# A change to a kernel

A Trainium2 kernel in Tile. Each change is traced through the code before it is run; then its result is given, and at the end why.

## The inputs

From the reference program:

~~~python
D_MODEL = 1024
BATCH = 1
SEQ = 2048
DEPTH = 1
FOURIER_WIDTH = D_MODEL // 2
FOURIER_GROUPS = 4
FOURIER_GROUP_CH = FOURIER_WIDTH // FOURIER_GROUPS
SSM_WIDTH = D_MODEL // 2
SSM_GROUP_CH = 16
SSM_GROUPS = SSM_WIDTH // SSM_GROUP_CH
SSM_STATE = 64
DT_MIN = 1e-3
DT_MAX = 1e-1
N_BRANCHES = 2
IN_WIDTH = FOURIER_WIDTH + SSM_WIDTH + N_BRANCHES * D_MODEL
MOE_GROUPS = 8
EXPERTS_PER_GROUP = 8
N_EXPERTS = MOE_GROUPS * EXPERTS_PER_GROUP
MOE_TOP_K = 2
D_EXPERT = D_MODEL // 2
MOE_BLOCK = 128
RMS_EPS = 1e-6
kernel_name = "hybrid_fnet_s5_hiermoe_encoder_block"
_drawn_inputs = setup_inputs
def setup_inputs(seed: int = 0) -> dict:
    key = jax.random.key(seed)
    ks = jax.random.split(key, 24)
    f32 = jnp.float32
    def nrm(k, shape, scale):
        return jax.random.normal(k, shape, f32) * scale
    S, F, D = SSM_WIDTH, FOURIER_WIDTH, D_MODEL
    G, N, C = SSM_GROUPS, SSM_STATE, SSM_GROUP_CH
    n_idx = jnp.arange(N, dtype=f32)
    return {
        'x': nrm(ks[0], (BATCH, SEQ, D), 1.0),
        'mix_norm_g': 1.0 + nrm(ks[1], (DEPTH, D), 0.02),
        'w_in': nrm(ks[2], (DEPTH, D, IN_WIDTH), D ** -0.5),
        'w_fourier_out': nrm(ks[3], (DEPTH, F, D), F ** -0.5),
        'ssm_A_re': -0.5 + nrm(ks[4], (DEPTH, 2, G, N), 0.01),
        'ssm_A_im': math.pi * n_idx + nrm(ks[5], (DEPTH, 2, G, N), 0.01),
        'ssm_log_dt': jax.random.uniform(ks[6], (DEPTH, 2, G), f32, math.log(DT_MIN), math.log(DT_MAX)),
        'ssm_B_re': nrm(ks[7], (DEPTH, 2, G, N, C), (2 * C) ** -0.5),
        'ssm_B_im': nrm(ks[8], (DEPTH, 2, G, N, C), (2 * C) ** -0.5),
        'ssm_C_re': nrm(ks[9], (DEPTH, 2, G, C, N), N ** -0.5),
        'ssm_C_im': nrm(ks[10], (DEPTH, 2, G, C, N), N ** -0.5),
        'ssm_D': nrm(ks[11], (DEPTH, S), 1.0),
        'ssm_w_glu': nrm(ks[12], (DEPTH, S, S), S ** -0.5),
        'w_ssm_out': nrm(ks[13], (DEPTH, S, D), S ** -0.5),
        'w_out': nrm(ks[14], (DEPTH, D, D), D ** -0.5),
        'ffn_norm_g': 1.0 + nrm(ks[15], (DEPTH, D), 0.02),
        'router_group_w': nrm(ks[16], (DEPTH, D, MOE_GROUPS), D ** -0.5),
        'router_group_b': nrm(ks[17], (DEPTH, MOE_GROUPS), 0.01),
        'router_expert_w': nrm(ks[18], (DEPTH, D, N_EXPERTS), D ** -0.5),
        'router_expert_b': nrm(ks[19], (DEPTH, N_EXPERTS), 0.01),
        'expert_w_gate': nrm(ks[20], (DEPTH, N_EXPERTS, D, D_EXPERT), D ** -0.5),
        'expert_w_up': nrm(ks[21], (DEPTH, N_EXPERTS, D, D_EXPERT), D ** -0.5),
        'expert_w_down': nrm(ks[22], (DEPTH, N_EXPERTS, D_EXPERT, D), D_EXPERT ** -0.5),
        'final_norm_g': 1.0 + nrm(ks[23], (D,), 0.02),
    }
def setup_inputs(seed=0):
    import zlib
    import numpy as np
    out = dict(_drawn_inputs(seed))
    spreads = {}
    factors = {'mix_norm_g': 3.353,
     'ssm_A_re': 64.0,
     'router_group_b': 37.183,
     'router_expert_b': 21.602,
     'final_norm_g': 8.453,
     'ssm_B_re': 2.814,
     'ssm_B_im': 2.72,
     'ssm_C_re': 2.7,
     'ssm_C_im': 2.8,
     'ffn_norm_g': 4.885}
    for name, (base, spread) in spreads.items():
        noise = np.random.default_rng([zlib.crc32(name.encode()), seed]).standard_normal(out[name].shape)
        drawn = base * np.exp(spread * noise) if base else spread * noise
        out[name] = __import__('jax').numpy.asarray(drawn.astype(out[name].dtype))
    for name, factor in factors.items():
        out[name] = (out[name] * factor).astype(out[name].dtype)
    return out
~~~

## The kernel

This version passes the check below. Parts that the changes do not touch are left out, as marked.

~~~python
import math
from contextlib import ExitStack
import numpy as np
import concourse.bass as bass
import concourse.tile as tile
from concourse import mybir
from concourse.masks import make_identity
F32 = mybir.dt.float32
F32R = mybir.dt.float32r
I32 = mybir.dt.int32
AF = mybir.ActivationFunctionType
OP = mybir.AluOpType
PSUM = bass.MemoryType.PSUM
DRAM = bass.MemoryType.DRAM
P = 128
T = 2048
D = 1024
KD = 8
EPS = 1e-6
class Pair:
    def __init__(self, h, l):
        self.h, self.l = h, l
    def __getitem__(self, key):
        return Pair(self.h[key], self.l[key])
class K:
    def __init__(self, ctx, tc, ins, out, dbg=None):
        self.ctx, self.tc, self.nc = ctx, tc, tc.nc
        self.i, self.out, self.dbg = ins, out, dbg or {}
    def pair(self, pool, shape, tag, bufs=None):
        kw = {} if bufs is None else {"bufs": bufs}
        h = pool.tile(shape, F32R, name=tag + "_h", tag=tag + "_h", **kw)
        l = pool.tile(shape, F32R, name=tag + "_l", tag=tag + "_l", **kw)
        return Pair(h, l)
    def split(self, dst, src):
        nc = self.nc
        nc.scalar.copy(dst.h, src)
        nc.vector.tensor_tensor(out=dst.l, in0=src, in1=dst.h.bitcast(F32), op=OP.subtract)
    def mm3(self, out, a, b, start, stop):
        mm = self.nc.tensor.matmul
        mm(out, a.h, b.h, start=start, stop=False)
        mm(out, a.h, b.l, start=False, stop=False)
        mm(out, a.l, b.h, start=False, stop=stop)
    def rsqrt_mean(self, pool, ss, n, tag):
        nc = self.nc
        v = pool.tile([P, n], F32, name=tag + "v", tag=tag + "v")
        y = pool.tile([P, n], F32, name=tag + "y", tag=tag + "y")
        t = pool.tile([P, n], F32, name=tag + "t", tag=tag + "t")
        nc.vector.tensor_scalar(v, ss, 1.0 / D, EPS, op0=OP.mult, op1=OP.add)
        nc.gpsimd.tensor_tensor(out=y, in0=v, in1=self.mhalf[:, :n], op=OP.pow)
        nc.vector.tensor_tensor(out=t, in0=y, in1=y, op=OP.mult)
        nc.vector.tensor_tensor(out=t, in0=t, in1=v, op=OP.mult)
        nc.vector.tensor_scalar(t, t, -0.5, 1.5, op0=OP.mult, op1=OP.add)
        nc.vector.tensor_tensor(out=y, in0=y, in1=t, op=OP.mult)
        return y
    def consts(self):
        nc, tc = self.nc, self.tc
        cp = self.cp = self.ctx.enter_context(tc.tile_pool(name="const", bufs=1))
        self.ident = cp.tile([P, P], F32, name="ident")
        make_identity(nc, self.ident)
        self.mhalf = cp.tile([P, 8], F32, name="mhalf")
        nc.vector.memset(self.mhalf, -0.5)
        self.dr = self.ctx.enter_context(tc.tile_pool(name="dr", bufs=1, space=DRAM))
        self.x2 = self.dr.tile([T, D], F32, name="x2")
    def stage_a(self):
        nc, tc, i = self.nc, self.tc, self.i
        dr = self.dr
        self.hT = [dr.tile([P, KD, T], F32, name="hTh"), dr.tile([P, KD, T], F32, name="hTl")]
        self.zs = dr.tile([32, 16, 16, P], F32, name="zs")
        self.ab_cx = ExitStack()
        abp = self.ab_cx.enter_context(tc.tile_pool(name="abp", bufs=1, side="left"))
        self.A = self.pair(abp, [P, 8, 260], "A")
        self.B = self.pair(abp, [P, 8, 256], "B")
        self.Am = self.pair(abp, [1, 260], "Am")
        with ExitStack() as cx, tc.using_default_side("right"):
            wp = cx.enter_context(tc.tile_pool(name="a_w", bufs=1))
            ld = cx.enter_context(tc.tile_pool(name="a_ld", bufs=3))
            p2 = cx.enter_context(tc.tile_pool(name="a_p2", bufs=2))
            p1 = cx.enter_context(tc.tile_pool(name="a_p1", bufs=1))
            ptr = cx.enter_context(tc.tile_pool(name="a_ptr", bufs=3, space=PSUM))
            pzs = cx.enter_context(tc.tile_pool(name="a_pzs", bufs=2, space=PSUM))
            pzf = cx.enter_context(tc.tile_pool(name="a_pzf", bufs=3, space=PSUM))
            g1 = p1.tile([P, D], F32, name="g1")
            nc.sync.dma_start(g1, i["mix_norm_g"].broadcast_to([P, D]))
            def load_pair(p):
                x = ld.tile([P, 2, D], F32, name="x", tag="ld")
                nc.sync.dma_start(x, i["x"][:, 2 * p : 2 * p + 2, :])
                return x
            def front(p, x):
                ss = p2.tile([P, 2], F32, name="ss")
                junk = p2.tile([P, D], F32, name="junk", tag="tmp")
# ... lines 91 to 96 left out
                sd = [p2.tile([P, KD, P], F32, name=n, tag="tmp") for n in ("s_raw", "d_raw")]
                for kk in range(4):
                    pt = ptr.tile([P, 2, 2, P], F32, name="pt")
# ... lines 100 to 104 left out
                    fb = p2.tile([P, 2, P], F32, name="fb")
# ... lines 106 to 108 left out
                S = self.pair(p2, [P, KD, P], "S")
# ... lines 110 to 117 left out
            for c in range(2):
                raw = ld.tile([P, 4, 512], F32, name="raw", tag="ld")
                nc.scalar.dma_start(raw, i["w_s"][:, 4 * c : 4 * c + 4, :])
                self.split(ws[:, 4 * c : 4 * c + 4], raw)
            cs = p1.tile([P, P], F32, name="cs")
# ... lines 123 to 127 left out
            def fold():
                for c in range(2):
                    raw = ld.tile([P, 4, 512], F32, name="rawf", tag="ld")
                    nc.scalar.dma_start(raw, i["w_f"][:, :, 512 * c : 512 * c + 512])
                    for k in range(4):
                        pf = pzf.tile([P, 4, P], F32, name="pf", tag="pzf")
# ... lines 134 to 143 left out
            def mms(p, hp, S, Dd):
                for m2 in range(2):
                    pz = pzs.tile([P, 2, 2 * P], F32, name="pz")
# ... lines 147 to 150 left out
                    z = p2.tile([P, 2, 2, P], F32, name="z")
# ... lines 152 to 167 left out
                pa = pzf.tile([P, 260], F32, name="pa", tag="pzf")
# ... lines 169 to 171 left out
                pb = pzf.tile([P, 256], F32, name="pb", tag="pzf")
# ... lines 173 to 175 left out
                if p == 0:
                    pm = pzf.tile([P, 260], F32, name="pm", tag="pzf")
# ... lines 178 to 186 left out
    def stage_f(self):
        nc, tc, i, dr = self.nc, self.tc, self.i, self.dr
        self.yf = dr.tile([P, KD, T], F32, name="yf")
        rx = self.f_cx = ExitStack()
        zp = rx.enter_context(tc.tile_pool(name="f_z", bufs=1, side="right"))
        p2 = rx.enter_context(tc.tile_pool(name="f_p2", bufs=2, side="right"))
        ps1 = rx.enter_context(tc.tile_pool(name="f_ps1", bufs=1, space=PSUM))
        ps2 = rx.enter_context(tc.tile_pool(name="f_ps2", bufs=2, space=PSUM))
        ZH = zp.tile([P, 4, 1026], F32R, name="ZH")
        ZL = zp.tile([P, 4, 1026], F32R, name="ZL")
        Z = Pair(ZH, ZL)
        ZN = zp.tile([96, 1026], F32R, name="ZN")
        nc.gpsimd.memset(ZN.bitcast(F32), 0.0)
        W = self.pair(zp, [P, 4, D], "W")
        WN = zp.tile([96, D], F32R, name="WN")
        nc.gpsimd.memset(WN.bitcast(F32), 0.0)
        with ExitStack() as cx:
            tp = cx.enter_context(tc.tile_pool(name="f_tab", bufs=1, side="left"))
            ld = cx.enter_context(tc.tile_pool(name="f_ld", bufs=2, side="left"))
            odd_r = tp.tile([1, 258], F32, name="odd_r")
            odd = tp.tile([1, 258], F32R, name="odd")
            nc.sync.dma_start(odd_r, i["t_odd"])
            nc.scalar.copy(odd, odd_r)
            def table(trig):
                te = self.pair(tp, [P, 4, 258], "te" + trig)
                to = self.pair(tp, [P, 4, 512], "to" + trig)
                for src, dst, n in (("t_e" + trig, te, 258), ("t_o" + trig, to, 512)):
                    for h in range(2):
                        raw = ld.tile([P, 2, n], F32, name="raw_t", tag="raw")
                        nc.sync.dma_start(raw, i[src][:, 2 * h : 2 * h + 2])
                        self.split(dst[:, 2 * h : 2 * h + 2], raw)
                return te, to
            tabs = {"c": table("c"), "s": table("s")}
            def dft(src, m, trig, cols, am=None):
                te, to = tabs[trig]
                ee = ps1.tile([P, 258], F32, name="ee", tag="ee", bufs=2)
                eo = ps1.tile([P, 258], F32, name="eo", tag="eo")
                oo = ps2.tile([P, 512], F32, name="oo", tag="oo")
# ... lines 225 to 233 left out
                E = p2.tile([P, 514], F32, name="E")
                z = p2.tile([P, 1026], F32, name="z")
                es = p2.tile([P, 258], F32, name="es")
                nc.scalar.copy(es[:m], ee[:m])
                tt = nc.vector.tensor_tensor
                def pm(out, a, b, plus):
                    if plus or trig == "c":
                        tt(out=out, in0=a, in1=b, op=OP.add if plus else OP.subtract)
                    else:
                        tt(out=out, in0=b, in1=a, op=OP.subtract)
# ... lines 244 to 276 left out
            for t, op in ((0, OP.add), (1, OP.subtract)):
                for h in range(2):
                    a = ld.tile([P, D], F32, name="wfo_a", tag="raw")
                    b = ld.tile([P, D], F32, name="wfo_b", tag="raw2")
# ... lines 281 to 284 left out
            wn = ld.tile([4, D], F32, name="wn", tag="raw")
# ... lines 286 to 289 left out
        for fb in range(KD):
            fs = slice(fb * P, (fb + 1) * P)
            for h in range(2):
                hs = slice(512 * h, 512 * h + 512)
                pp = ps1.tile([P, 512], F32, name="pp", tag="ee", bufs=2)
                qq = ps2.tile([P, 512], F32, name="qq", tag="oo")
# ... lines 296 to 300 left out
                pc = p2.tile([P, 4, P], F32, name="pc", tag="E")
                nc.scalar.copy(pc, pp.rearrange("p (q c) -> p q c", q=4))
                yt = p2.tile([P, 4, 2, P], F32, name="yt", tag="z")
# ... lines 304 to 307 left out
        row = zp.tile([2, D], F32, name="row")
        for h in range(2):
            hs = slice(512 * h, 512 * h + 512)
            pr = ps1.tile([2, 512], F32, name="pr", tag="eo")
# ... lines 312 to 318 left out
    def cmul(self, eng, o, a, b, t):
        tt = eng.tensor_tensor
        tt(out=t[0], in0=a[0], in1=b[0], op=OP.mult)
        tt(out=t[1], in0=a[1], in1=b[1], op=OP.mult)
        tt(out=o[0], in0=t[0], in1=t[1], op=OP.subtract)
        tt(out=t[0], in0=a[0], in1=b[1], op=OP.mult)
        tt(out=t[1], in0=a[1], in1=b[0], op=OP.mult)
        tt(out=o[1], in0=t[0], in1=t[1], op=OP.add)
    def round_to_int(self, x):
        ts = self.nc.vector.tensor_scalar
        ts(x, x, 12582912.0, None, op0=OP.add)
        ts(x, x, 12582912.0, None, op0=OP.subtract)
    def horner(self, out, x, coef):
        nc = self.nc
        nc.vector.tensor_scalar(out, x, coef[0], coef[1], op0=OP.mult, op1=OP.add)
        for c in coef[2:]:
            nc.vector.tensor_tensor(out=out, in0=out, in1=x, op=OP.mult)
            nc.vector.tensor_scalar(out, out, c, None, op0=OP.add)
    def exp(self, pool, x, n, tag):
        nc = self.nc
        k, r, o = (pool.tile([P, n], F32, name=tag + q) for q in "kro")
        e = pool.tile([P, n], I32, name=tag + "e")
# ... lines 341 to 351 left out
    def cos_sin(self, pool, th, n, co, si):
        nc = self.nc
        k, r, r2, q, c, s, t = (pool.tile([P, n], F32, name="cs_" + v) for v in ("k", "r", "r2", "q", "c", "s", "t"))
# ... lines 355 to 380 left out
    def ssm_setup(self, sp):
        nc, tc, i = self.nc, self.tc, self.i
        G = 32
        new = lambda n, shape: sp.tile([P] + shape, F32, name=n)
# ... lines 385 to 392 left out
        with ExitStack() as cx:
            tp = cx.enter_context(tc.tile_pool(name="s_tmp", bufs=1, side="right"))
            V = nc.vector
            tt, ts = V.tensor_tensor, V.tensor_scalar
            t = lambda n, shape=[G]: tp.tile([P] + shape, F32, name=n)
# ... lines 398 to 452 left out
            for lvl in range(2):
                R = self.rot[lvl]
# ... lines 455 to 468 left out
    def stage_s(self):
        nc, tc, i, dr = self.nc, self.tc, self.i, self.dr
        V, GP, A = nc.vector, nc.gpsimd, nc.scalar
        G, CG = 32, 4
        self.yg = dr.tile([32, 16, 16, P], F32, name="yg")
        cx = self.s_cx = ExitStack()
        rp = lambda n, b: cx.enter_context(tc.tile_pool(name=n, bufs=b, side="right"))
        sp = rp("s_sp", 1)
        self.ssm_setup(sp)
        p1, p2, p3 = rp("s_p1", 1), rp("s_p2", 2), rp("s_p3", 3)
        pss = cx.enter_context(tc.tile_pool(name="s_pss", bufs=2, space=PSUM))
        psy = cx.enter_context(tc.tile_pool(name="s_psy", bufs=1, space=PSUM))
        psk = cx.enter_context(tc.tile_pool(name="s_psk", bufs=1, space=PSUM))
        fl, bl = slice(0, 64), slice(64, 128)
        nbb = p1.tile([P, G, 16], F32, name="nbb")
        V.tensor_scalar(nbb, self.bb[1], -1.0, None, op0=OP.mult)
        dd = p1.tile([16, G, 16], F32, name="dd")
        nc.sync.dma_start(dd, i["s_d"].broadcast_to([16, 512]).rearrange("p (g o) -> p g o", o=16))
        V.tensor_tensor(out=dd, in0=dd, in1=self.ident[0:16, 0:16].unsqueeze(1).to_broadcast([16, G, 16]), op=OP.mult)
        hs = [p1.tile([P, 2, 2, 257], F32, name=f"hs{q}") for q in range(2)]
        bp = [[p1.tile([P, CG, 48], F32, name=f"bp{q}{r}") for r in range(2)] for q in range(2)]
# ... lines 490 to 493 left out
        def prep(ch):
            gs = slice(CG * ch, CG * ch + CG)
            t4 = [p1.tile([P, CG, 256], F32, name=f"t4{q}") for q in range(2)]
# ... lines 497 to 500 left out
            win = tuple(p1.tile([P, CG, 8, 16], F32, name=f"win{q}") for q in range(2))
            self.cmul(GP, win, per(self.pw_w, 16), bch(self.bb), tw)
            cy = tuple(p2.tile([P, CG, 8, 16], F32, name=f"cy{q}") for q in range(2))
            self.cmul(GP, cy, per(self.pw_c, 16), bch(self.cc), tw)
            tab = tuple(p2.tile([P, CG, 256], F32, name=f"tab{q}") for q in range(2))
# ... lines 506 to 508 left out
            winT = p1.tile([P, 2, CG, P], F32, name="winT")
            for q in range(2):
                pk = psk.tile([P, CG, P], F32, name="pw", tag="pk")
# ... lines 512 to 518 left out
            kx = p1.tile([48, CG, P], F32, name="kx")
            for h in range(2):
                pk = psk.tile([48, 2, 144], F32, name="pkk", tag="pk")
# ... lines 522 to 531 left out
            kd = dr.tile([16, CG, 240], F32, name=f"kd{ch}")
            nc.sync.dma_start(kd[:, :, 112:240], kx[0:16])
            nc.sync.dma_start(kd[:, :, 0:112], kx[32:48, :, 0:112])
            toep = p2.tile([P, CG, P], F32, name="toep")
# ... lines 536 to 538 left out
        def load_u(ch):
            u = p2.tile([P, CG, 2, P], F32, name="u")
            src = self.zs[CG * ch : CG * ch + CG].rearrange("g (h s) i c -> (s i) (g h) c", h=2)
            nc.sync.dma_start(u.rearrange("p g h c -> p (g h) c"), src)
            return u
        def main(ch, pr, u):
            winT, cy, tab, toep = pr
            yg = p1.tile([P, CG, 2, P], F32, name="ygt")
            y0 = p1.tile([16, CG, 2, P], F32, name="y0")
            for h in range(2):
                sx = p2.tile([P, 2, 2, 256], F32, name="sx")
                for g in range(2):
                    gg = 2 * h + g
                    ps = pss.tile([P, 2, 256], F32, name="ps")
# ... lines 553 to 557 left out
                m1 = p1.tile([P, 2, 2, 256], F32, name="m1")
                m2 = p1.tile([P, 2, 2, 256], F32, name="m2")
# ... lines 560 to 576 left out
                py = psy.tile([P, 2, 256], F32, name="py")
# ... lines 578 to 583 left out
                ga = p1.tile([P, 2, 256], F32, name="ga")
                gb = p1.tile([P, 2, 256], F32, name="gb")
# ... lines 586 to 606 left out
        for ch in range(nch):
            nx = (prep(ch + 1), load_u(ch + 1)) if ch + 1 < nch else None
            main(ch, *st)
            st = nx
    def stage_g(self):
        nc, tc, i, dr = self.nc, self.tc, self.i, self.dr
        self.mf = dr.tile([P, KD, T], F32, name="mf")
        self.gt = dr.tile([P, KD, T], F32, name="gt")
        with ExitStack() as cx:
            lp = lambda n, b: cx.enter_context(tc.tile_pool(name=n, bufs=b, side="left"))
            hp, p2 = lp("g_h", 1), lp("g_p2", 2)
            pg = cx.enter_context(tc.tile_pool(name="g_ps", bufs=2, space=PSUM))
            for half in range(2):
                cs = slice(1024 * half, 1024 * half + 1024)
                h = []
                for k in range(KD):
                    hk = self.pair(hp, [P, 1024], f"hk{k}")
                    nc.sync.dma_start(hk.h.bitcast(F32), self.hT[0][:, k, cs])
                    nc.sync.dma_start(hk.l.bitcast(F32), self.hT[1][:, k, cs])
                    h.append(hk)
                for mb in range(16):
                    w = self.pair(p2, [P, KD, P], "wg")
                    for k in range(0, KD, 4):
                        raw = p2.tile([P, 4, P], F32, name="wg_raw")
                        nc.sync.dma_start(raw, i["w_g"][mb, :, k : k + 4])
                        self.split(w[:, k : k + 4], raw)
                    for b in range(2):
                        c0 = 1024 * half + 512 * b
                        ps = pg.tile([P, 512], F32, name="pg")
                        for k in range(KD):
                            self.mm3(ps, w[:, k], h[k][:, 512 * b : 512 * b + 512], k == 0, k == KD - 1)
                        t = p2.tile([P, 512], F32, name="gt_t")
                        nc.scalar.activation(t, ps, AF.Tanh, scale=0.5)
                        if mb < 8:
                            y = p2.tile([P, 512], F32, name="gt_y", bufs=1)
                            nc.sync.dma_start(y, self.yf[:, mb, c0 : c0 + 512])
                            nc.vector.scalar_tensor_tensor(t, t, 1.0, y, op0=OP.add, op1=OP.mult)
                        dst = self.mf if mb < 8 else self.gt
                        nc.sync.dma_start(dst[:, mb % 8, c0 : c0 + 512], t)
    def stage_m(self):
        nc, tc, i, dr = self.nc, self.tc, self.i, self.dr
        V, A = nc.vector, nc.scalar
        self.route_setup()
        with ExitStack() as cx:
            lp = lambda n, b: cx.enter_context(tc.tile_pool(name=n, bufs=b, side="left"))
            wp = lp("m_w", 1)
            pm = cx.enter_context(tc.tile_pool(name="m_ps", bufs=3, space=PSUM))
            po = cx.enter_context(tc.tile_pool(name="m_po", bufs=2, space=PSUM))
            pt = self.pt = cx.enter_context(tc.tile_pool(name="m_pt", bufs=2, space=PSUM))
            def weights(name, kd, n):
                w = self.pair(wp, [P, kd, n], name)
                for k in range(0, kd, 2):
                    raw = rw_p.tile([P, 2, n], F32, name="raw_" + name, tag="raw")
                    nc.sync.dma_start(raw, i[name][:, k : k + 2])
                    self.split(w[:, k : k + 2], raw)
                return w
            rx = ExitStack()
            rw_p = rx.enter_context(tc.tile_pool(name="m_raw", bufs=3, side="left"))
            wglu = weights("w_glu", 4, 512)
            wso = weights("w_so", 4, D)
            wo = weights("w_out", 8, D)
            rw = wp.tile([P, KD, 72], F32, name="rw")
            nc.sync.dma_start(rw, i["w_r"])
            rb = wp.tile([P, 72], F32, name="rb")
            nc.sync.dma_start(rb, i["b_r"].broadcast_to([P, 72]))
            g2 = wp.tile([P, D], F32, name="g2")
            nc.sync.dma_start(g2, i["ffn_norm_g"].broadcast_to([P, D]))
            rx.close()
            p1, p2 = lp("m_p1", 1), lp("m_p2", 2)
            slot = [0, 8] + [0] * 14
            for t in range(1, 8):
                slot[2 * t] = t
                slot[17 - 2 * t] = 8 + t
            def glu(b):
                yr = p2.tile([P, 4, 256], F32, name="yr")
                for t in range(2):
                    for k in range(4):
                        nc.sync.dma_start(yr[:, k, t * P : t * P + P], self.yg[8 * k : 8 * k + 8, slot[2 * b + t]])
                yp = self.pair(p1, [P, 4, 256], "yp")
                self.split(yp, yr)
                y2 = self.pair(p1, [P, 4, 256], "y2")
                for m in range(4):
                    ps = pm.tile([P, 256], F32, name="pglu", tag="pm")
                    for k in range(4):
                        self.mm3(ps, wglu[:, k, m * P : m * P + P], yp[:, k], k == 0, k == 3)
                    t = p2.tile([P, 256], F32, name="tglu", tag="t512")
                    A.activation(t, ps, AF.Tanh, scale=0.25)
                    V.scalar_tensor_tensor(yr[:, m], t, 1.0, yr[:, m], op0=OP.add, op1=OP.mult)
                    self.split(y2[:, m], yr[:, m])
                return y2
            def merge(b, y2):
                mg = self.pair(p2, [P, KD, 256], "mg")
                bs = slice(256 * b, 256 * b + 256)
                for fb in range(KD):
                    f = p2.tile([P, 256], F32, name="mf_l")
                    nc.sync.dma_start(f, self.mf[:, fb, bs])
                    g = p2.tile([P, 256], F32, name="gt_l")
                    nc.sync.dma_start(g, self.gt[:, fb, bs])
                    ps = pm.tile([P, 256], F32, name="pso", tag="pm")
                    for k in range(4):
                        self.mm3(ps, wso[:, k, fb * P : fb * P + P], y2[:, k], k == 0, k == 3)
                    V.scalar_tensor_tensor(g, g, 1.0, ps, op0=OP.add, op1=OP.mult)
                    V.scalar_tensor_tensor(g, f, 4.0, g, op0=OP.mult, op1=OP.add)
                    self.split(mg[:, fb], g)
                return mg
            def out_tile(t, mg):
                tt = t % 2
                x = p2.tile([P, D], F32, name="x_l")
                nc.sync.dma_start(x, i["x"][:, t])
                for h in range(2):
                    ps = po.tile([P, 512], F32, name="po")
                    for k in range(KD):
                        self.mm3(ps, mg[:, k, tt * P : tt * P + P], wo[:, k, 512 * h : 512 * h + 512], k == 0, k == KD - 1)
                    hs = slice(512 * h, 512 * h + 512)
                    V.scalar_tensor_tensor(x[:, hs], ps, 0.125, x[:, hs], op0=OP.mult, op1=OP.add)
                nc.sync.dma_start(self.x2[t * P : t * P + P], x)
                hn = p2.tile([P, D], F32, name="hn")
                ss = p2.tile([P, 1], F32, name="ss2")
# ... lines 725 to 727 left out
                hT = p2.tile([P, KD, P], F32, name="hnT", bufs=1)
                for kk in range(2):
                    ptt = pt.tile([P, 4, P], F32, name="ptt", tag="pt")
# ... lines 731 to 733 left out
                pl = pt.tile([P, 72], F32, name="pl", tag="pt")
                for k in range(KD):
                    nc.tensor.matmul(pl, hT[:, k], rw[:, k], start=k == 0, stop=k == KD - 1)
                lg = p2.tile([P, 72], F32, name="lg")
# ... lines 738 to 744 left out
    def route_setup(self):
        nc, tc, i, dr = self.nc, self.tc, self.i, self.dr
        rp = self.rp = self.ctx.enter_context(tc.tile_pool(name="route", bufs=1, side="right"))
        self.tab = dr.tile([T * 64, 4], F32, name="tab")
        self.y01 = dr.tile([2 * T, D], F32, name="y01")
        self.tri = rp.tile([P, P], F32, name="tri")
        nc.sync.dma_start(self.tri, i["c_tri"])
        self.ones = rp.tile([P, P], F32, name="ones")
        nc.vector.memset(self.ones, 1.0)
        self.w8 = rp.tile([P, 8], F32, name="w8")
        nc.sync.dma_start(self.w8, i["c_w8"].broadcast_to([P, 8]))
        self.iota = rp.tile([P, 64], F32, name="iota")
        nc.sync.dma_start(self.iota, i["c_iota"].broadcast_to([P, 64]))
        idf = rp.tile([P, 16, 2, 2], F32, name="idf")
        nc.sync.dma_start(idf, i["c_ids"])
        self.ids = rp.tile([P, 16, 2, 2], I32, name="ids")
        nc.vector.tensor_copy(self.ids, idf)
        self.msum = rp.tile([P, 64], F32, name="msum")
        nc.vector.memset(self.msum, 0.0)
        with tc.tile_pool(name="route_e", bufs=1, side="right") as ep:
            emp = ep.tile([P, P, 4], F32, name="emp")
            nc.vector.memset(emp, 0.0)
            nc.vector.memset(emp[:, :, 0:2].bitcast(I32), 1 << 20)
            ev = self.tab.rearrange("(a p b) f -> a p (b f)", p=P, b=P)
            for a in range(T * 64 // P // P):
                nc.sync.dma_start(ev[a], emp.rearrange("p b f -> p (b f)"))
        self.rp2 = self.ctx.enter_context(tc.tile_pool(name="route2", bufs=2, side="right"))
    def route(self, t, lg, inv):
        nc, V = self.nc, self.nc.vector
        rp = self.rp2
        new = lambda n, *sh: rp.tile([P, *sh], F32, name="r_" + n)
        ts, tt, stt = V.tensor_scalar, V.tensor_tensor, V.scalar_tensor_tensor
        X = mybir.AxisListType.X
# ... lines 778 to 780 left out
        def first_max(out, vals, m):
            V.tensor_reduce(out=m, in_=vals, axis=X, op=OP.max)
            stt(code, vals, m, self.w8, op0=OP.is_equal, op1=OP.mult)
            V.tensor_reduce(out=cm, in_=code, axis=X, op=OP.max)
            ts(out, code, cm, None, op0=OP.is_equal)
        first_max(oh[:, 0], gl, mx[:, 0:1])
        ts(mx[:, 3:4], mx[:, 0:1], -0.5, None, op0=OP.mult)
        th, den, pg = new("th", 8), new("den", 8), new("pg", 1)
        nc.scalar.activation(th, gl, AF.Tanh, bias=mx[:, 3:4], scale=0.5)
        ts(den, th, -1.0, 1.0, op0=OP.mult, op1=OP.add)
        V.reciprocal(den, den)
        stt(th, th, 1.0, den, op0=OP.add, op1=OP.mult)
        V.tensor_reduce(out=pg, in_=th, axis=X, op=OP.add)
        V.reciprocal(pg, pg)
        sel, es = new("sel", 8, 8), new("es", 8)
        tt(out=sel, in0=el, in1=oh[:, 0].unsqueeze(2).to_broadcast([P, 8, 8]), op=OP.mult)
        V.tensor_reduce(out=es, in_=sel.rearrange("p g e -> p e g"), axis=X, op=OP.add)
        first_max(oh[:, 1], es, mx[:, 1:2])
        stt(es, oh[:, 1], -1e30, es, op0=OP.mult, op1=OP.add)
        first_max(oh[:, 2], es, mx[:, 2:3])
        d, td = new("d", 1), new("td", 1)
        tt(out=d, in0=mx[:, 1:2], in1=mx[:, 2:3], op=OP.subtract)
        nc.scalar.activation(td, d, AF.Tanh, scale=0.5)
        ts(pg, pg, 0.25, None, op0=OP.mult)
        ent = rp.tile([P, 2, 4], F32, name="r_ent")
        nc.vector.tensor_copy(ent[:, :, 0:2].bitcast(I32), self.ids[:, t])
        for k, sg in ((0, 1.0), (1, -1.0)):
            stt(d, td, sg, pg, op0=OP.mult, op1=OP.mult)
            tt(out=ent[:, k, 2:3], in0=pg, in1=d, op=OP.add)
            V.tensor_copy(ent[:, k, 3:4], inv)
        oe = new("oe", 2, 8, 8)
        for k in range(2):
            tt(out=oe[:, k], in0=oh[:, 0].unsqueeze(2).to_broadcast([P, 8, 8]), in1=oh[:, 1 + k].unsqueeze(1).to_broadcast([P, 8, 8]), op=OP.mult)
        of = oe.rearrange("p k g e -> p k (g e)")
        m = new("m", 64)
        tt(out=m, in0=of[:, 0], in1=of[:, 1], op=OP.add)
        pr = self.pt.tile([P, 64], F32, name="pr", tag="pt")
        nc.tensor.matmul(pr, self.tri, m, start=True, stop=False)
        nc.tensor.matmul(pr, self.ones, self.msum, start=False, stop=True)
        comb, sl = new("comb", 64), new("sl", 2)
        stt(comb, pr, 64.0, self.iota, op0=OP.mult, op1=OP.add)
        for k in range(2):
            tt(out=sel.rearrange("p g e -> p (g e)"), in0=of[:, k], in1=comb, op=OP.mult)
            V.tensor_reduce(out=sl[:, k : k + 1], in_=sel.rearrange("p g e -> p (g e)"), axis=X, op=OP.add)
        si = rp.tile([P, 2], I32, name="r_si")
        V.tensor_copy(si, sl)
        tt(out=self.msum, in0=self.msum, in1=m, op=OP.add)
        for k in range(2):
            nc.gpsimd.indirect_dma_start(
                out=self.tab, out_offset=bass.IndirectOffsetOnAxis(ap=si[:, k : k + 1], axis=0), in_=ent[:, k], in_offset=None)
    def stage_e(self):
        nc, tc, i = self.nc, self.tc, self.i
        V, A, GP = nc.vector, nc.scalar, nc.gpsimd
        cx = ExitStack()
        lp = lambda n, b: cx.enter_context(tc.tile_pool(name=n, bufs=b, side="left"))
        p1, p2, rawp, wp = lp("e_p1", 1), lp("e_p2", 2), lp("e_raw", 6), lp("e_w", 4)
        pt = cx.enter_context(tc.tile_pool(name="e_pt", bufs=2, space=PSUM))
        pgu = cx.enter_context(tc.tile_pool(name="e_pgu", bufs=4, space=PSUM))
        py = cx.enter_context(tc.tile_pool(name="e_py", bufs=2, space=PSUM))
        g2 = p1.tile([P, D], F32, name="g2e")
        nc.sync.dma_start(g2, i["ffn_norm_g"].broadcast_to([P, D]))
        NX = 3
        xgs = [p1.tile([P, D], F32, name=f"xg{q}") for q in range(NX)]
        for x in xgs:
            GP.memset(x, 0.0)
        pc = pt.tile([P, 64], F32, name="pc", tag="pt")
        nc.tensor.matmul(pc, self.ones, self.msum, start=True, stop=True)
        nb, cum, le, ov = (p1.tile([P, n], F32, name=q) for q, n in (("nb", 64), ("cum", 64), ("le", 64), ("ov", 4)))
        V.tensor_scalar(nb, pc, -1.0, 1.0 / 128, op0=OP.add, op1=OP.mult)
        V.tensor_scalar(nb, nb, -0.5 + 1.0 / 256, None, op0=OP.add)
        self.round_to_int(nb)
        V.tensor_scalar(nb, nb, 0.0, None, op0=OP.max)
        V.tensor_tensor_scan(cum, self.ones[:, 0:64], nb, 0.0, op0=OP.mult, op1=OP.add)
        part = p1.tile([P, 1], F32, name="part")
        nc.sync.dma_start(part, i["c_part"])
        V.tensor_scalar(le, cum, part, None, op0=OP.is_le)
        V.tensor_reduce(out=ov[:, 0:1], in_=le, axis=mybir.AxisListType.X, op=OP.add)
        V.tensor_tensor(out=le, in0=le, in1=nb, op=OP.mult)
        V.tensor_reduce(out=ov[:, 1:2], in_=le, axis=mybir.AxisListType.X, op=OP.add)
        V.scalar_tensor_tensor(ov[:, 1:2], ov[:, 1:2], -1.0, part, op0=OP.mult, op1=OP.add)
        V.tensor_scalar(ov[:, 1:2], ov[:, 1:2], 1.0, 128.0, op0=OP.add, op1=OP.mult)
        V.tensor_copy(ov[:, 2:3], cum[:, 63:64])
        V.tensor_copy(ov[:, 3:4], cum[:, 63:64])
        ovi = p1.tile([P, 4], I32, name="ovi")
        V.tensor_copy(ovi, ov)
        ovd = self.dr.tile([P, 4], I32, name="ovd")
        nc.sync.dma_start(ovd, ovi)
        row = p1.tile([1, P, 4], I32, name="ovrow")
        nc.sync.dma_start(row, ovd.unsqueeze(0))
        def slots(pool, src, n, tag):
            tb = pool.tile([P, n, 4], F32, name="tb" + tag)
            nc.sync.dma_start(tb, src)
            fl = pool.tile([P, n], F32, name="fl" + tag)
            V.tensor_copy(fl, tb[:, :, 1].bitcast(I32))
            V.tensor_scalar(fl, fl, float(T), None, op0=OP.is_lt)
            return tb, fl
        def weights(src, q):
            out = []
            for h in range(2):
                raw = rawp.tile([P, 2048], F32, name="raw")
                nc.sync.dma_start(raw, src[q, h])
                w = self.pair(wp, [P, 2048], "w")
                self.split(w, raw)
                out.append(w)
            return out
        def expert(tb, fl, e, xg, src):
            idx = lambda c: tb[:, e, c : c + 1].bitcast(I32)
            GP.indirect_dma_start(out=xg, out_offset=None, in_=self.x2, in_offset=bass.IndirectOffsetOnAxis(ap=idx(0), axis=0),
                                  bounds_check=T - 1, oob_is_err=False)
            xf = p2.tile([P, D], F32, name="xf")
            GP.tensor_scalar(xf, xg, fl[:, e : e + 1], None, op0=OP.mult)
            xn = p2.tile([P, D], F32, name="xn")
            V.scalar_tensor_tensor(xn, xg, tb[:, e, 3:4], g2, op0=OP.mult, op1=OP.mult)
            xT = self.pair(p2, [P, KD, P], "xT")
            for kk in range(2):
                ps = pt.tile([P, 4, P], F32, name="pst", tag="pt")
                for k in range(4):
                    nc.tensor.transpose(ps[:, k], xn[:, (4 * kk + k) * P : (4 * kk + k + 1) * P], self.ident)
                self.split(xT[:, 4 * kk : 4 * kk + 4], ps)
            gu = []
            for q in range(2):
                ps = pgu.tile([P, 512], F32, name="pgu")
                for h, w in enumerate(weights(src, q)):
                    for k in range(4):
                        kd = 4 * h + k
                        self.mm3(ps, xT[:, kd], w[:, 512 * k : 512 * k + 512], kd == 0, kd == KD - 1)
                gu.append(ps)
            a = p2.tile([P, 512], F32, name="a")
            A.activation(a, gu[0], AF.Tanh, scale=0.5)
            V.scalar_tensor_tensor(a, a, 1.0, gu[0], op0=OP.add, op1=OP.mult)
            V.tensor_tensor(out=a, in0=a, in1=gu[1], op=OP.mult)
            aT = self.pair(p2, [P, 4, P], "aT")
            ps = pt.tile([P, 4, P], F32, name="psa", tag="pt")
            for k in range(4):
                nc.tensor.transpose(ps[:, k], a[:, k * P : k * P + P], self.ident)
            self.split(aT, ps)
            yo = [py.tile([P, 512], F32, name="py") for h in range(2)]
            for h, w in enumerate(weights(src, 2)):
                for k in range(2):
                    kd = 2 * h + k
                    for n in range(2):
                        self.mm3(yo[n], aT[:, kd], w[:, 1024 * k + 512 * n : 1024 * k + 512 * n + 512], kd == 0, kd == 3)
            r = p2.tile([P, D], F32, name="r")
            for n in range(2):
                ns = slice(512 * n, 512 * n + 512)
                V.scalar_tensor_tensor(r[:, ns], yo[n], tb[:, e, 2:3], xf[:, ns], op0=OP.mult, op1=OP.add)
            GP.indirect_dma_start(out=self.y01, out_offset=bass.IndirectOffsetOnAxis(ap=idx(1), axis=0), in_=r, in_offset=None,
                                  bounds_check=2 * T - 1, oob_is_err=False)
        tb, fl = slots(p1, self.tab[0 : P * 64].rearrange("(s e) f -> s e f", e=64), 64, "m")
        for e in range(64):
            expert(tb, fl, e, xgs[e % NX], i["w_e"][e])
        tot = nc.values_load(row[0:1, 0, 2:3], min_val=0, max_val=32)
        tabv = self.tab.rearrange("(s e) f -> s e f", e=64)
        with tc.For_i(0, tot) as j:
            er = nc.values_load(row[0:1, bass.ds(j, 1), 0:1], min_val=0, max_val=63)
            br = nc.values_load(row[0:1, bass.ds(j, 1), 1:2], min_val=0, max_val=T - 128)
            to, fo = slots(p1, tabv[bass.ds(br, P), bass.ds(er, 1)], 1, "o")
            expert(to, fo, 0, xgs[0], i["w_e"][bass.ds(er, 1)].rearrange("o q h p n -> (o q) h p n"))
        cx.close()
    def stage_z(self):
        nc, tc, i = self.nc, self.tc, self.i
        V, A = nc.vector, nc.scalar
        with ExitStack() as cx:
            lp = lambda n, b: cx.enter_context(tc.tile_pool(name=n, bufs=b, side="left"))
            p1, p3 = lp("z_p1", 1), lp("z_p3", 3)
            g = p1.tile([P, D], F32, name="gf")
            nc.sync.dma_start(g, i["final_norm_g"].broadcast_to([P, D]))
            for t in range(16):
                y = [p3.tile([P, D], F32, name=f"y{k}") for k in range(2)]
                for k in range(2):
                    nc.sync.dma_start(y[k], self.y01[T * k + t * P : T * k + t * P + P])
                V.tensor_tensor(out=y[0], in0=y[0], in1=y[1], op=OP.add)
                ss = p3.tile([P, 1], F32, name="ssz")
                A.activation(y[1], y[0], AF.Square, accum_out=ss)
                inv = self.rsqrt_mean(p3, ss, 1, "z")
                V.scalar_tensor_tensor(y[1], y[0], inv, g, op0=OP.mult, op1=OP.mult)
                nc.scalar.dma_start(self.out[t * P : t * P + P], y[1])
def perm():
    tok = np.zeros((16, P), np.int64)
    c = np.arange(64)
    tok[0, :64], tok[0, 64:] = 16 * c, 16 * c + 8
    tok[1, :64], tok[1, 64:] = (T - 16 * c), T - 16 * c - 8
    tok[1, 0] = T // 2
    for p in range(1, 8):
        cc = np.arange(P)
        tok[2 * p], tok[2 * p + 1] = 16 * cc + p, T - 16 * cc - p
    return tok
def host_arrays(inp):
    a = {}
# ... lines 970 to 973 left out
    w = inp["w_in"][0]
    kp = lambda m: c(m.reshape(-1, P, m.shape[-1]).transpose(1, 0, 2))
    a["w_s"] = kp(w[:, 512:1024])
    a["w_f"] = kp(c(w[:, :512].T))
# ... lines 978 to 987 left out
    sc = 1.0 / 512
    ang = lambda ps, l: 2 * np.pi * (np.outer(n[list(ps)].ravel(), l) % T) / T
    tab = lambda ps, l, f: (sc * f(ang(ps, l))).reshape(4, P, len(l)).transpose(1, 0, 2)
    ec = tab((0, 4, 2, 6), le, np.cos).copy()
    ec[0, 0] = sc * (le % 2 == 0)
# ... lines 993 to 1002 left out
    pad = np.zeros((4, D), np.float32)
    us, ds = (np.concatenate([wf[:, q].reshape(252, D), pad]) for q in (kk, P - kk))
    r2 = lambda m: m.reshape(2, P, D)
    a["w_fo"] = c(np.concatenate([r2(up.reshape(256, D)), r2(dn.reshape(256, D)), r2(us), r2(ds)]).transpose(1, 0, 2))
    a["w_fn"] = c(wf[:, 64])
    lane = lambda m: c(m[0].transpose(0, 2, 1).reshape(P, 32))
    a["s_are"], a["s_aim"] = lane(inp["ssm_A_re"]), lane(inp["ssm_A_im"])
    a["s_dt"] = c(inp["ssm_log_dt"][0])
# ... lines 1011 to 1021 left out
    a["final_norm_g"] = c(inp["final_norm_g"][None])
    f = lambda m: np.ascontiguousarray(m, dtype=np.float32)
    a["c_tri"] = f(np.triu(np.ones((P, P)), 1))
    a["c_w8"] = f(np.arange(8, 0, -1)[None])
# ... lines 1026 to 1028 left out
    a["c_ids"] = f(np.stack([np.stack([ids, ids + T * k], -1) for k in range(2)], 2))
    gu = [inp["expert_w_" + q][0].reshape(64, 2, 4, P, 512).transpose(0, 1, 3, 2, 4).reshape(64, 2, P, 2048) for q in ("gate", "up")]
    dn = inp["expert_w_down"][0].reshape(64, 2, 2, P, D).transpose(0, 1, 3, 2, 4).reshape(64, 2, P, 2048)
    a["w_e"] = np.stack([*gu, dn], 1)
    return a
def build(tc, ins, out):
    with ExitStack() as ctx:
        k = K(ctx, tc, ins, out)
        k.consts()
        k.stage_a()
        k.stage_f()
        k.stage_s()
        k.stage_g()
        k.s_cx.close()
        k.stage_m()
        k.stage_e()
        k.stage_z()
def kernel(**inputs):
# ... lines 1047 to 1049 left out
    arrays = {f"in_{n}": a for n, a in host_arrays(inputs).items()}
    nc = bacc.Bacc("TRN2", target_bir_lowering=False, num_devices=1)
    ins = {n[3:]: nc.dram_tensor(n, a.shape, mybir.dt.from_np(a.dtype), kind="ExternalInput").ap() for n, a in arrays.items()}
    out = nc.dram_tensor("out_0", (T, D), F32, kind="ExternalOutput").ap()
    with tile.TileContext(nc) as tc:
        build(tc, ins, out)
    r = run_bass_kernel_spmd(nc, [arrays], core_ids=[0])
    got = np.empty((T, D), np.float32)
    got[perm().ravel()] = r.results[0]["out_0"]
    return got[None]
~~~

## The check

Each version is built for the chip and then run in the instruction-level simulator with its race detector on. The run must end, and the outputs must be finite and agree with the reference within bounds. A version can fail by a data race, a semaphore race, a deadlock, NaN or inf, wrong values, a read of memory that it has not written, or a refusal by the build. The simulator fills memory that was never written with NaN and refuses most reads of bytes that still belong to an earlier tile. Tile gives a tile its slot at its first write; tiles of one tag take their slots in the order in which the code first writes them, while other ready work may be reordered; a deadlock over slots is found when the kernel is built. The race detector takes semaphore waits and drains, with what follows from them, as order. Queue order serves between TensorE's matmuls and transposes, except in the row-tile case below; on another engine it does not order a compute instruction's write after an earlier compute instruction's read, whatever the distance. It also counts as data races, when nothing orders them, two engines on one PSUM bank and 32-partition quadrant, reads included; two matmuls from different row tiles of one tiling mode into one bank and quadrant; and two Pool instructions in which different Q7 cores both read or both write the same 16 partitions, the cores being counted from each operand's start partition. A wait on an engine's compute instruction covers its earlier compute instructions. Most reads of SBUF or PSUM bytes last written under another tensor's name are refused, padding included.

## Change 1, to the kernel above

~~~diff
--- before.py
+++ after.py
@@ -833,7 +833,7 @@
         V, A, GP = nc.vector, nc.scalar, nc.gpsimd
         cx = ExitStack()
         lp = lambda n, b: cx.enter_context(tc.tile_pool(name=n, bufs=b, side="left"))
-        p1, p2, rawp, wp = lp("e_p1", 1), lp("e_p2", 2), lp("e_raw", 6), lp("e_w", 4)
+        p1, p2, rawp, wp = lp("e_p1", 1), lp("e_p2", 2), lp("e_raw", 6), lp("e_w", 5)
         pt = cx.enter_context(tc.tile_pool(name="e_pt", bufs=2, space=PSUM))
         pgu = cx.enter_context(tc.tile_pool(name="e_pgu", bufs=4, space=PSUM))
         py = cx.enter_context(tc.tile_pool(name="e_py", bufs=2, space=PSUM))
@@ -874,68 +874,147 @@
             V.tensor_copy(fl, tb[:, :, 1].bitcast(I32))
             V.tensor_scalar(fl, fl, float(T), None, op0=OP.is_lt)
             return tb, fl
-        def weights(src, q):
-            out = []
-            for h in range(2):
-                raw = rawp.tile([P, 2048], F32, name="raw")
-                nc.sync.dma_start(raw, src[q, h])
-                w = self.pair(wp, [P, 2048], "w")
-                self.split(w, raw)
-                out.append(w)
-            return out
-        def expert(tb, fl, e, xg, src):
-            idx = lambda c: tb[:, e, c : c + 1].bitcast(I32)
-            GP.indirect_dma_start(out=xg, out_offset=None, in_=self.x2, in_offset=bass.IndirectOffsetOnAxis(ap=idx(0), axis=0),
+        def gather(tb, e, xg):
+            GP.indirect_dma_start(out=xg, out_offset=None, in_=self.x2,
+                                  in_offset=bass.IndirectOffsetOnAxis(ap=tb[:, e, 0:1].bitcast(I32), axis=0),
                                   bounds_check=T - 1, oob_is_err=False)
+        def load(src):
+            raw = rawp.tile([P, 2048], F32, name="raw")
+            nc.sync.dma_start(raw, src)
+            return raw
+        def split_w(raw, pool_engine):
+            w = self.pair(wp, [P, 2048], "w")
+            A.copy(w.h, raw)
+            (GP if pool_engine else V).tensor_tensor(out=w.l, in0=raw, in1=w.h.bitcast(F32), op=OP.subtract)
+            return w
+        def norm(tb, fl, e, xg):
             xf = p2.tile([P, D], F32, name="xf")
-            GP.tensor_scalar(xf, xg, fl[:, e : e + 1], None, op0=OP.mult)
-            xn = p2.tile([P, D], F32, name="xn")
+            A.activation(xf, xg, AF.Copy, scale=fl[:, e : e + 1])
+            xn = p1.tile([P, D], F32, name="xn")
             V.scalar_tensor_tensor(xn, xg, tb[:, e, 3:4], g2, op0=OP.mult, op1=OP.mult)
+            return xf, xn
+        def t_x(xn):
             xT = self.pair(p2, [P, KD, P], "xT")
             for kk in range(2):
                 ps = pt.tile([P, 4, P], F32, name="pst", tag="pt")
                 for k in range(4):
                     nc.tensor.transpose(ps[:, k], xn[:, (4 * kk + k) * P : (4 * kk + k + 1) * P], self.ident)
                 self.split(xT[:, 4 * kk : 4 * kk + 4], ps)
-            gu = []
-            for q in range(2):
-                ps = pgu.tile([P, 512], F32, name="pgu")
-                for h, w in enumerate(weights(src, q)):
-                    for k in range(4):
-                        kd = 4 * h + k
-                        self.mm3(ps, xT[:, kd], w[:, 512 * k : 512 * k + 512], kd == 0, kd == KD - 1)
-                gu.append(ps)
+            return xT
+        def mm_gu(ps, xT, w, h):
+            for k in range(4):
+                kd = 4 * h + k
+                self.mm3(ps, xT[:, kd], w[:, 512 * k : 512 * k + 512], kd == 0, kd == KD - 1)
+        def silu(g):
             a = p2.tile([P, 512], F32, name="a")
-            A.activation(a, gu[0], AF.Tanh, scale=0.5)
-            V.scalar_tensor_tensor(a, a, 1.0, gu[0], op0=OP.add, op1=OP.mult)
-            V.tensor_tensor(out=a, in0=a, in1=gu[1], op=OP.mult)
+            A.activation(a, g, AF.Tanh, scale=0.5)
+            V.scalar_tensor_tensor(a, a, 1.0, g, op0=OP.add, op1=OP.mult)
+            return a
+        def t_a(a):
             aT = self.pair(p2, [P, 4, P], "aT")
             ps = pt.tile([P, 4, P], F32, name="psa", tag="pt")
             for k in range(4):
                 nc.tensor.transpose(ps[:, k], a[:, k * P : k * P + P], self.ident)
             self.split(aT, ps)
-            yo = [py.tile([P, 512], F32, name="py") for h in range(2)]
-            for h, w in enumerate(weights(src, 2)):
-                for k in range(2):
-                    kd = 2 * h + k
-                    for n in range(2):
-                        self.mm3(yo[n], aT[:, kd], w[:, 1024 * k + 512 * n : 1024 * k + 512 * n + 512], kd == 0, kd == 3)
+            return aT
+        def mm_d(yo, aT, w, h):
+            for k in range(2):
+                kd = 2 * h + k
+                for n in range(2):
+                    self.mm3(yo[n], aT[:, kd], w[:, 1024 * k + 512 * n : 1024 * k + 512 * n + 512], kd == 0, kd == 3)
+        def result(tb, e, yo, xf):
             r = p2.tile([P, D], F32, name="r")
             for n in range(2):
                 ns = slice(512 * n, 512 * n + 512)
                 V.scalar_tensor_tensor(r[:, ns], yo[n], tb[:, e, 2:3], xf[:, ns], op0=OP.mult, op1=OP.add)
-            GP.indirect_dma_start(out=self.y01, out_offset=bass.IndirectOffsetOnAxis(ap=idx(1), axis=0), in_=r, in_offset=None,
-                                  bounds_check=2 * T - 1, oob_is_err=False)
+            return r
+        def scatter(tb, e, r):
+            GP.indirect_dma_start(out=self.y01, out_offset=bass.IndirectOffsetOnAxis(ap=tb[:, e, 1:2].bitcast(I32), axis=0),
+                                  in_=r, in_offset=None, bounds_check=2 * T - 1, oob_is_err=False)
+        g_tile = lambda: pgu.tile([P, 512], F32, name="pgu")
+        y_tiles = lambda: [py.tile([P, 512], F32, name="py") for h in range(2)]
         tb, fl = slots(p1, self.tab[0 : P * 64].rearrange("(s e) f -> s e f", e=64), 64, "m")
-        for e in range(64):
-            expert(tb, fl, e, xgs[e % NX], i["w_e"][e])
+        E = 64
+        order = [(e, q, h) for s in range(E + 1) for e, q in ((s, 0), (s, 1), (s - 1, 2)) for h in range(2) if 0 <= e < E]
+        pos = {c: n for n, c in enumerate(order)}
+        raws, ws = {}, {}
+        LOAD, SPLIT, SPLIT_P = 6, 2, 3
+        on_pool = lambda c: c[1] > 0 and c[2] == 1
+        with tc.manual_schedule():
+            def load_to(n):
+                while len(raws) < min(n, len(order)):
+                    e, q, h = c = order[len(raws)]
+                    raws[c] = load(i["w_e"][e, q, h])
+            def advance(n):
+                load_to(n + LOAD)
+                for m, lead, p in ((n + SPLIT_P, SPLIT_P, True), (n + SPLIT, SPLIT, False)):
+                    for mm in range(m + 1):
+                        if mm < len(order) and order[mm] not in ws and on_pool(order[mm]) == p:
+                            ws[order[mm]] = split_w(raws[order[mm]], p)
+            xT, xf, aT, a, yo = {}, {}, {}, {}, {}
+            load_to(LOAD)
+            gather(tb, 0, xgs[0])
+            gather(tb, 1, xgs[1])
+            xf[0], xn = norm(tb, fl, 0, xgs[0])
+            xT[0] = t_x(xn)
+            for s in range(E + 1):
+                if s < E:
+                    n0 = pos[s, 0, 0]
+                    pg, pu = g_tile(), g_tile()
+                    advance(n0)
+                    mm_gu(pg, xT[s], ws[s, 0, 0], 0)
+                    if s > 1:
+                        scatter(tb, s - 2, r)
+                    if s + 2 < E:
+                        gather(tb, s + 2, xgs[(s + 2) % NX])
+                    advance(n0 + 1)
+                    mm_gu(pg, xT[s], ws[s, 0, 1], 1)
+                    if s + 1 < E:
+                        xf[s + 1], xn = norm(tb, fl, s + 1, xgs[(s + 1) % NX])
+                    advance(n0 + 2)
+                    mm_gu(pu, xT[s], ws[s, 1, 0], 0)
+                    a[s] = silu(pg)
+                    advance(n0 + 3)
+                    mm_gu(pu, xT[s], ws[s, 1, 1], 1)
+                    if s + 1 < E:
+                        xT[s + 1] = t_x(xn)
+                    V.tensor_tensor(out=a[s], in0=a[s], in1=pu, op=OP.mult)
+                elif s > 1:
+                    scatter(tb, s - 2, r)
+                if s > 0:
+                    n0 = pos[s - 1, 2, 0]
+                    y = y_tiles()
+                    advance(n0)
+                    mm_d(y, aT[s - 1], ws[s - 1, 2, 0], 0)
+                    advance(n0 + 1)
+                    mm_d(y, aT[s - 1], ws[s - 1, 2, 1], 1)
+                if s < E:
+                    aT[s] = t_a(a[s])
+                if s > 0:
+                    r = result(tb, s - 1, y, xf[s - 1])
+            scatter(tb, E - 1, r)
         tot = nc.values_load(row[0:1, 0, 2:3], min_val=0, max_val=32)
         tabv = self.tab.rearrange("(s e) f -> s e f", e=64)
         with tc.For_i(0, tot) as j:
             er = nc.values_load(row[0:1, bass.ds(j, 1), 0:1], min_val=0, max_val=63)
             br = nc.values_load(row[0:1, bass.ds(j, 1), 1:2], min_val=0, max_val=T - 128)
             to, fo = slots(p1, tabv[bass.ds(br, P), bass.ds(er, 1)], 1, "o")
-            expert(to, fo, 0, xgs[0], i["w_e"][bass.ds(er, 1)].rearrange("o q h p n -> (o q) h p n"))
+            src = i["w_e"][bass.ds(er, 1)].rearrange("o q h p n -> (o q) h p n")
+            wt = lambda q, h: split_w(load(src[q, h]), False)
+            gather(to, 0, xgs[0])
+            xo, xn = norm(to, fo, 0, xgs[0])
+            xT_o = t_x(xn)
+            pg, pu = g_tile(), g_tile()
+            for q, ps in enumerate((pg, pu)):
+                for h in range(2):
+                    mm_gu(ps, xT_o, wt(q, h), h)
+            a_o = silu(pg)
+            V.tensor_tensor(out=a_o, in0=a_o, in1=pu, op=OP.mult)
+            aT_o = t_a(a_o)
+            y = y_tiles()
+            for h in range(2):
+                mm_d(y, aT_o, wt(2, h), h)
+            scatter(to, 0, result(to, 0, y, xo))
         cx.close()
     def stage_z(self):
         nc, tc, i = self.nc, self.tc, self.i
~~~

### Trace

1. Hunks in order.
   - `lp("e_w", 4)` becomes 5: tags `w_h` and `w_l`, one more slot each.
   - `weights` and `expert` are split into `gather`, `load`, `split_w`, `norm`, `t_x`, `mm_gu`, `silu`, `t_a`, `mm_d`, `result` and `scatter`.
   - `xf` is now written by ScalarE instead of Pool. It stays in `p2`, which has two slots. `xn` moves from `p2` to `p1`.
   - Some `w.l` subtractions go to Pool.
   - The 64-expert loop becomes a software pipeline under `tc.manual_schedule()`, with `order`, `pos`, `raws`, `ws`, and the leads 6, 2 and 3.
   - The overflow loop calls the same pieces in sequence.

2. Space. `e_p1` holds g2e 4096, three xg 12288, nb/cum/le 768, ov/part/ovi 96 (padded), ovrow 2048, tbm 1024, flm 256, tbo/flo 64 and xn 4096, which gives 24736 bytes. `e_p2` holds xf 4096, xT 8192, a 2048, aT 4096 and r 4096, which is 22528, twice 45056. `e_raw` is 6 × 8192 = 49152. `e_w` is 5 × 16384 = 81920. The left side comes to 200864. Besides these, const is 544 and, on the right, route is 2080 and route2 about 3.5 KB (part of `route` is left out), so the total is about 207000 against about 212,800. It fits. PSUM is 2 + 4 + 2 = 8 banks, as before.

3. New operands. `A.activation(xf, xg, AF.Copy, scale=fl[:, e : e + 1])` reads SBUF with a [P, 1] scale. The Trainium skill's page "ScalarE: Activation LUTs" allows scale as a per-partition pointer operand. Pool's `tensor_tensor` reads `raw` and `w.h` and writes `w.l`, all in SBUF, all at partition 0, so each Q7 core keeps its own 16 partitions. No PSUM operand reaches Pool. These are legal.

4. Chunk order. For s=0, `order` gives (0,0,0), (0,0,1), (0,1,0), (0,1,1) at 0..3. For s=1 it gives (1,0,0)..(1,1,1) at 4..7 and (0,2,0), (0,2,1) at 8 and 9. `pos[s,0,0]` is 4+6(s-1) for s≥1. At s=64 only (63,2,0) and (63,2,1) remain, at 382 and 383, and the length is 384. The consumer order is the same. No index error.

5. Do the raw slots suffice? `advance(n)` loads up to index n+5, reusing the slot of chunk n-1. `advance(n-1)` has already split everything up to n+1. At n=1, raw 6 takes the slot of raw 0, which was split in `advance(0)`. At n=383 nothing is left to load. Closed by `load_to(n + LOAD)` standing after the earlier splits.

6. Do the w slots suffice? `advance(0)` splits chunk 3 on Pool, then 0, 1, 2, so four are live. `advance(1)` adds nothing. `advance(2)` adds 4 while 2, 3 are unread, and chunks 0 and 1 are already read. `advance(3)` adds 5, with 3 and 4 unread. In a middle trip n..n+3 are at most four, below five. Chunk 3 is allocated first and read after 0, 1, 2, so a strict rotation would make chunk 5 ask for chunk 3's slot too early. Allocation is from a pool of free slots, however, and those of 0, 1 and 2 are free by then. This does not give a failure on the documented allocator.

7. The other rotating tiles.
   - `xT[s+1]` is written after the last `mm_gu` of s and reuses the slot of `xT[s-1]`, which is finished.
   - `a[s]` (two slots) is read by `t_a` in the same trip.
   - `aT[s]` is written after `mm_d` of s-1; the slot it takes is that of `aT[s-2]`, also finished.
   - `y_tiles()` at s reuses the banks whose reader `result(tb, s - 1 ...)` stood at the end of trip s-1.
   - `r` from trip s-1 is scattered early in trip s, before the next `result`. At s=1 the name is not touched, because of `if s > 1`.
   - `xn` has one slot: its write in `norm` precedes `t_x(xn)` in the same trip, and the previous `t_x` is in the previous trip.
   - `xgs[(s + 2) % NX]` at s=1 is xg0, last read by `norm` before the loop; xg1 was read in trip 0. Fine.

8. What about `xf`, with two slots? Its writes are at `xf[0], xn = norm(...)` before the loop and `xf[s + 1], xn = norm(...)` in trip s. Its only reader is `r = result(tb, s - 1, y, xf[s - 1])`, the last statement of trip s.
   - Before the loop: xf[0] takes slot 0.
   - Trip 0: xf[1] takes slot 1. There is no `result`, since s>0 is false.
   - Trip 1: after `mm_gu(pg, xT[1], ws[1,0,1], 1)`, xf[2] is to be written. xf[0] still has its reader at the end of trip 1, and xf[1] is read in trip 2. Both slots are held.

   Three tiles are therefore live: xf[s-1], xf[s] and xf[s+1]. A free pool does not help here, as no slot is free under any choice.

9. Could the reader be reached anyway? `result(tb, 0, y, xf[0])` needs `mm_d` on chunks 8 and 9. Their `A.copy(w.h, raw)` comes in `advance(6)` and later, that is after `norm` in the code. Under `tc.manual_schedule()` the code's order is taken as the schedule, judging by the name and by the hand-made leads. ScalarE's write of xf[2] then stands ahead of the splits of chunk 8 and of `silu(pg)`. ScalarE would wait for VectorE's `result`, `result` for TensorE's `mm_d`, and `mm_d` for ScalarE's later split. This is a true cycle, and ScalarE's queue is strict FIFO. If the context still let ready work pass, the ScalarE write of xf[2] could be put off until after `result`, since nothing in trip 1 reads xf[2]. That is the one escape.

10. Did the old code have this? There `xf` was written and read in one `expert` call, so two slots sufficed. The change stretches its life to about two trips and leaves `p2` at two.

11. The overflow loop uses `wt(q, h)` once per matmul group, with one xf, xn, aT, two pgu and two py. Each is written and read within the trip. Indices `src[q, h]` match the rearrangement. Nothing is found there.

12. Values. Scatter of expert s-2 uses its own `tb` column, and the gathers depend on x2 and their own `tb` column. Empty rows keep scale 0 through `fl`. The arithmetic is unchanged, so no value fault is seen. Pool's waits on `raw` and `w.h` are supplied by Tile.

13. Weighing. The only fault found is the third live `xf` in trip 1, at the write of xf[2]. With order kept as written it is certain and comes at build time, before any simulated access. The expected result is a deadlock over slots. The doubt is whether the manual schedule really holds the written order.

Verdict before the run: it deadlocks (chance of passing: 7 in 100).

### Result

The version deadlocked.

~~~text
DeadlockException: Deadlock detected!
Tile xf_12009 (needed by I-12010, InstActivation from kernel.py::892) is waiting for a slot of tag 'xf' (without tag= or offset=, a tile's tag is its name) of pool 'e_p2' (bufs=2); all of that tag's slots are held by xf_11832, xf_11899.
Tile raw_12089 (needed by I-12090, InstDMACopy from kernel.py::883) is waiting for a slot of tag 'raw' (without tag= or offset=, a tile's tag is its name) of pool 'e_raw' (bufs=6); all of that tag's slots are held by raw_11924, raw_11970, raw_11995, raw_12013, raw_12038, raw_12071.
If the tiles on a line above must be live at the same time, raise bufs= for their tag or give some of them another tag.
  line 1133, in kernel: with tile.TileContext(nc) as tc:
~~~

## Trying a fix

Step 8 found it. xf_12009 is xf[2], written in trip 1 by `norm`; xf_11832 and xf_11899 are xf[0] and xf[1], holding both slots. The raw_12089 line follows from step 9's cycle: chunk 8's split waits behind that write. The tag needs three slots.

~~~diff
--- before.py
+++ after.py
@@ -889,5 +889,5 @@
             return w
         def norm(tb, fl, e, xg):
-            xf = p2.tile([P, D], F32, name="xf")
+            xf = p2.tile([P, D], F32, name="xf", bufs=3)
             A.activation(xf, xg, AF.Copy, scale=fl[:, e : e + 1])
             xn = p1.tile([P, D], F32, name="xn")
~~~

With three slots, xf[s-1], xf[s] and xf[s+1] coexist, and `result` frees the first before the next trip's `norm`. By steps 5 to 7 the other rotating tiles suffice in code order. The slot adds 4096 bytes, giving about 211100 against about 212,800; the left-out part of `route2` makes that estimate likely rather than exact. A race or an operand fault hidden by the deadlock remains possible, but success is the likelier outcome. Chance of passing: 82 in 100.

The patched version passed the check.

The run confirms that a third `xf` slot ends the deadlock and that the build finds the space; the patched version was not run on a chip. The patch cures the fault for the check, at 4096 more bytes per partition, and gives up no overlap and no part of the change. The forecast's `route2` size rested on left-out lines. No other printed tag needs mending.

## Why change 1 failed

The deciding rule is in the message: tiles of one tag that must be live at the same time need as many slots. Waiting is no way out when the read that frees a slot depends on work queued behind the waiting write.

The old `expert` wrote and read `xf` within one call, before the next expert's call, so its two slots always came free by reads that stood earlier in the code.

That the written order is kept follows likely from `tc.manual_schedule()`; the message fits it.

On a chip. The build stops while the instructions are being ordered, so no program exists and nothing reaches a chip.

The trace in hindsight. The forecast was right, and by the real cause: step 8 decided it and step 9 closed the cycle. Step 9's reading of `tc.manual_schedule()` was a guess, and the result bears it out: the `xf` write was not put off. Step 9 puts the `A.copy(w.h, raw)` of chunks 8 and 9 in "`advance(6)` and later": both are issued in `advance(6)`, chunk 9 by the Pool lead of 3 and chunk 8 by the lead of 2, and the cycle is the same.

To carry over. When a loop is turned into a hand-ordered software pipeline, count for each tile the copies live between its write and its last read, across trips, against the slots of its tag. Where they exceed the slots, see whether the freeing reader depends on instructions queued behind the waiting write.
